# A change to a kernel

A Trainium2 kernel in raw Bass. Each change is traced through the code before it is run; then its result is given, and at the end why.

## The inputs

From the reference program:

~~~python
D_MODEL = 2048
BATCH = 1
SEQ = 256
DEPTH = 1
MEM_LEN = 256
EPS = 1e-6
NEG_INF = -1e30
ROPE_THETA = 500000.0
Q_BLOCK = 128
DA_HEADS = 8
DA_DK = 64
DA_DV = 2 * DA_DK
NSA_HEADS = 16
NSA_GROUPS = 4
NSA_HPG = NSA_HEADS // NSA_GROUPS
NSA_DK = 64
CMP_LEN = 32
CMP_STRIDE = 16
CMP_HIDDEN = 128
SEL_LEN = 64
SEL_TOPK = 16
WINDOW = 512
FORCE_BONUS = 100.0
ROPE_DIM = DA_DK // 4
X_HEADS = 4
X_DH = 128
PEER_HEADS = 8
PEER_NKEYS = 128
PEER_EXPERTS = PEER_NKEYS * PEER_NKEYS
PEER_DQ = 256
PEER_TOPK = 16
PEER_CHUNK = 128
SPLIT_SIZES = (DA_HEADS * 2 * DA_DK, DA_HEADS * 2 * DA_DK, DA_HEADS * DA_DV,
               NSA_HEADS * NSA_DK, 6 * NSA_GROUPS * NSA_DK, NSA_HEADS * 3, 2 * D_MODEL)
IN_COLS = sum(SPLIT_SIZES)
SPLIT_POINTS = [int(o) for o in np.cumsum(SPLIT_SIZES)[:-1]]
kernel_name = 'hybrid_diffattn_nsa_peer_block'
~~~

The reference program's inputs, by name, type and shape:

~~~text
x: float32 [1, 256, 2048]
mem: float32 [1, 256, 2048]
positions: int32 [1, 256]
norm_mix_g: float32 [1, 2048]
w_in: float32 [1, 2048, 9776]
da_lambda_q1: float32 [1, 64]
da_lambda_k1: float32 [1, 64]
da_lambda_q2: float32 [1, 64]
da_lambda_k2: float32 [1, 64]
da_subln_g: float32 [1, 128]
nsa_cmp_pos: float32 [1, 32, 64]
nsa_cmpk_w1: float32 [1, 2048, 128]
nsa_cmpk_w2: float32 [1, 128, 64]
nsa_cmpv_w1: float32 [1, 2048, 128]
nsa_cmpv_w2: float32 [1, 128, 64]
w_branch_da: float32 [1, 1024, 2048]
w_branch_nsa: float32 [1, 1024, 2048]
w_out: float32 [1, 2048, 2048]
norm_x_g: float32 [1, 2048]
norm_mem_g: float32 [1, 2048]
w_xq: float32 [1, 2048, 512]
w_xkv: float32 [1, 2048, 1024]
w_xo: float32 [1, 512, 2048]
norm_ffn_g: float32 [1, 2048]
peer_wq: float32 [1, 2048, 2048]
peer_keys1: float32 [1, 128, 128]
peer_keys2: float32 [1, 128, 128]
peer_u: float32 [1, 16384, 2048]
peer_v: float32 [1, 16384, 2048]
norm_final_g: float32 [2048]
~~~

## The kernel

This version passes the check below. Parts that the changes do not touch are left out, as marked.

~~~python
import math
from contextlib import ExitStack
import numpy as np
import concourse.bass as bass
from concourse import mybir
# ... lines 6 to 12 stand in the diff
P = 128
D = 2048
S = 256
C = S // P
KT = D // P
# ... lines 18 to 26 stand in the diff
N_H, N_G, N_DK = 16, 4, 64
ZQ, ZK, ZV, NQ, NKV = 0, 1024, 2048, 3072, 4096
QKV_COLS = NKV + 6 * N_G * N_DK
NG_COLS = N_H * 3
# ... lines 31 to 36 left out
CMP_LEN, CMP_STRIDE = 32, 16
N_CMP = (S - CMP_LEN) // CMP_STRIDE + 1
X_H, X_DH = 4, 128
# ... lines 40 to 43 left out
HK = KS * NW // HW
HP = PIECES // 2
T_KV, T_QKV, T_NG, T_BG, T_BR, T_WO, T_XQ, T_XO, T_PQ = 0, 2, 13, 14, 22, 26, 30, 31, 32
# ... lines 47 to 53 stand in the diff
G_MIX, G_X2, G_QX = (G_OT + n for n in (8, 16, 24))
G_OX, G_X3, G_H0T, G_H0S = ((G_QX + n, G_QX + m) for n, m in ((2, 9), (3, 10), (7, 14), (8, 15)))
G_H1T, G_H1S = G_QX + 16, G_QX + 17
GQ = G_H1S + 1 - 4
T_CMP = T_QKV + K_CMP // NW
# ... lines 59 to 63 left out
XO_BANK = (4, 5, 4, 5, 6, 7, 1, 0)
# ... lines 65 to 78 left out
RES_KB = 157
# ... lines 80 to 87 left out
        self.eng, self.sem, self.n, self.var, self.per = eng, sem, 0, None, 0
# ... lines 89 to 93 left out
        self.var, self.per, self.first = var, per, self.n
# ... lines 95 to 98 left out
def block_program(nc, x, mem, positions, norm_mix_g, w_in, lq1, lk1, lq2, lk2, subln_g, cmp_pos, ck1, ck2,
# ... lines 100 to 102 left out
    with ctx:
        def sb(name, shape, dt=F32):
            return ctx.enter_context(nc.sbuf_tensor(name, shape, dt))
        def sem(name):
            return ctx.enter_context(nc.semaphore(name))
# ... lines 108 to 110 left out
        def at_kb(name, kb, shape, dt=F32):
            return nc.alloc_sbuf_tensor_at(name, shape, dt, offset=origin + int(kb * KB))
        wraw = at_kb("wraw", 0, [P, WR, KS, NW])
        gfin = at_kb("gfin", 0, [P, D])
        wq = at_kb("wq", 0, [P, 8, KS, NW])
        wb = at_kb("wb", 48, [P, 8, KS, NW])
# ... lines 117 to 129 stand in the diff
        xn3_t = at_kb("xn3", RES_KB + 16, [P, C, D])
        xn3 = xn3_t[:, :, :]
# ... lines 132 to 134 left out
        xn = gates_flat[:, 0:C * D].rearrange("p (c d) -> p c d", c=C)
        mn = gates_flat[:, C * D:].rearrange("p (c d) -> p c d", c=C)
# ... lines 137 to 140 left out
        gmem, gmix, square_a = (big[:, n * D:(n + 1) * D] for n in (1, 2, 3))
# ... lines 142 to 155 left out
        xsT = arena[:, 0:2048].rearrange("p (t g s) -> p t g s", t=2, g=N_G)
        blk = arena[:, 2048:2048 + 2 * 960].rearrange("p (t l g n) -> p t l g n", t=2, l=CMP_LEN // 2, g=N_G)
# ... lines 158 to 174 left out
        kxT = sb("kxT", [P, X_H, S])
# ... lines 176 to 182 left out
        posT = sb("posT", [P, CMP_LEN])
# ... lines 184 to 192 left out
        ssq = sb("ssq", [P, 12])
# ... lines 194 to 238 left out
        B = [psum[:, n * NW:(n + 1) * NW] for n in range(8)]
# ... lines 240 to 243 left out
        x_landed = [sem(f"x_landed{q}") for q in range(4)]
        gmix_landed = [sem(f"gmix_landed{q}") for q in range(4)]
        small_landed, w1_landed, gx_landed, h_landed = map(sem, ("small_landed", "w1_landed", "gx_landed", "h_landed"))
# ... lines 247 to 254 stand in the diff
        nacc_free = [sem(f"nacc_free{c}") for c in range(C)]
        tp_ready = [sem(f"tp_ready{b}") for b in range(2)]
        tp_free = [sem(f"tp_free{b}") for b in range(2)]
        consts_ready, sq_done, ms_done, rstd_done, xn_done = map(sem, ("consts_ready", "sq_done", "ms_done", "rstd_done", "xn_done"))
        dve_steps, act_steps, pool_steps = map(sem, ("dve_steps", "act_steps", "pool_steps"))
        angle_ready, sin_done, rope_done = map(sem, ("angle_ready", "sin_done", "rope_done"))
        lam_in, lam_exp = sem("lam_in"), sem("lam_exp")
        cmp_staged, blk_ready, hid_ready, hid_done, cmp_ready, cmp_done = map(sem, ("cmp_staged", "blk_ready", "hid_ready", "hid_done", "cmp_ready", "cmp_done"))
# ... lines 263 to 267 left out
        subln_sq, subln_ms, subln_rstd, subln_done, mix_ready, h_done = map(sem, ("subln_sq", "subln_ms", "subln_rstd", "subln_done", "mix_ready", "h_done"))
# ... lines 269 to 300 left out
        def _(sp):
            def mem_quarter(q):
                cols = slice(q * NW, (q + 1) * NW)
                sp.dma_start(mn[:, :, cols], mem_v[:, :, cols]).then_inc(mem_landed[q], 16)
                if q:
                    sp.dma_start(gmem[:, cols], norm_mem_g[0][cols].partition_broadcast(P)).then_inc(gmem_landed[q], 16)
            def x_quarter(q):
                cols = slice(q * NW, (q + 1) * NW)
# ... lines 309 to 315 stand in the diff
                for n in range(PIECES):
# ... lines 317 to 329 left out
            first = T_CMP + 1 - T_QKV
# ... lines 331 to 359 left out
            def xo_piece(i):
                sp.dma_start(raw_pieces[i], xo[i % 2][:, :, i // 2 * NW:(i // 2 + 1) * NW]).then_inc(wq_landed[i], 16)
            def raw_piece(g):
                s = raw_slot(g)
                if g < 2 * HP:
                    src = pq_heads[g % HP][:, :, g // HP * HW:(g // HP + 1) * HW]
                    dst = head_wide(raw_pieces[s])
                else:
                    tile, n = 1 + (g - 2 * HP) // PIECES, g % PIECES
                    src = pq[n][:, :, tile * NW:(tile + 1) * NW]
                    dst = raw_pieces[s]
                sp.dma_start(dst, src).then_inc(wq_landed[s], 16)
            for n in range(PIECES):
                load(n, T_XQ, xq[n])
# ... lines 374 to 384 stand in the diff
            for g in range(HP, 2 * HP):
                raw_piece(g)
            sp.wait_ge(ev_done, 48 + X_H + 1)
# ... lines 388 to 574 left out
        def _(pe):
# ... lines 576 to 585 left out
            def transposes(n, tiles):
                bank = tp_begin(n)
# ... lines 588 to 606 stand in the diff
                        last.then_inc(acc0_ready if bank == 0 else nacc0_ready, 1)
            def quarter_evacuated(base, q):
# ... lines 609 to 646 left out
            for t in range(2):
                for c in range(C):
                    transposes(G_CMP + 2 * t + c, [(twice[:, t, c, g, :, :].rearrange("p h d -> p (h d)"), g * P) for g in range(N_G)])
# ... lines 650 to 667 stand in the diff
                pe.wait_ge(blk_ready, t + 1)
                for l in range(CMP_LEN // 2):
                    last = nc.tensor.matmul(B[5 + t][:, 0:60], w1[:, t, l, :], blk[:, t, l, :, :].rearrange("p g n -> p (g n)"),
# ... lines 671 to 785 left out
            def output_transposes(q):
                first = (ZQ, NQ)[q // 2]
# ... lines 788 to 790 left out
                elif q == 2:
                    pe.wait_ge(ev_done, 48 + 1)
                for c in range(C):
# ... lines 794 to 802 stand in the diff
                    pe.wait_ge(tp_free[c], i + (G_X2 // 2 + 1))
                    for t in range(4):
                        last = nc.tensor.transpose(B[2 + c][:, t * P:(t + 1) * P], stage_a[:, c, t * P:(t + 1) * P], ident[:, :])
                    last.then_inc(tp_ready[c], 1)
# ... lines 807 to 831 left out
            with pe.Fori(1, N_WO) as i:
                for n in range(PIECES):
                    if n == MIX_AFTER:
                        x2_transposes(i - 1)
# ... lines 836 to 850 stand in the diff
                    last.then_inc(acc0_ready, 1)
# ... lines 852 to 865 stand in the diff
            def XS(v):
# ... lines 867 to 873 left out
            def XV(v):
                hp, a, bank = v % 2, x_at[v % 2], B[5 if v == 1 else 7]
# ... lines 876 to 881 left out
            def xo_pass(p, ks=range(X_H)):
                c, n = p // X_H, p % X_H
                dst = B[XO_BANK[p]]
# ... lines 885 to 989 left out
            def v_slot(u, c, j, first=False, final=False):
# ... lines 991 to 993 left out
                for n in range(4):
# ... lines 995 to 1010 stand in the diff
            evacuated(G_QX + 1)
            for c in range(C):
                pe.wait_ge(acc_free[c], T_XQ + 2)
# ... lines 1014 to 1078 left out
        def _(act):
            A = nc.scalar.activation
# ... lines 1081 to 1087 stand in the diff
                    act.wait_ge(sq_done, count)
                A(junk, src, ACT.Square, accum_out=dst).then_inc(sq_done, 1)
# ... lines 1090 to 1113 stand in the diff
                else:
                    act.wait_ge(w_used, tile * PIECES + (PIECES + WR))
            def copy_acc(c, tile, acc, dst, norm):
                acc_wait(c, tile, acc)
                act.wait_ge(rstd_done, norm_count(norm, c))
                A(dst, B[c], ACT.Copy, scale=rstd[:, 2 * norm + c:2 * norm + c + 1]).then_inc(acc_free[c], 1)
# ... lines 1120 to 1161 stand in the diff
                qkv_tile(i)
            for t in range(2):
                for c in range(C):
# ... lines 1165 to 1179 stand in the diff
                act.wait_ge(hid_ready, t + 1)
                A(hid[:, t, :], B[5 + t][:, 0:60], ACT.Gelu).then_inc(hid_done, 1)
            act.wait_ge(rhalf_ready, 1)
            for c in range(C):
                act.wait_ge(tp_ready[c], G_NG // 2 + 1)
                A(gn[:, c, :], B[2 + c][:, 0:NG_COLS], ACT.Tanh, scale=rhalf[:, c:c + 1]).then_inc(tp_free[c], 1)
            act.wait_ge(cmp_ready, 1)
            A(kcT[:, :], B[7][0:64, 0:60], ACT.Copy).then_inc(cmp_done, 1)
# ... lines 1188 to 1193 stand in the diff
                for m in range(2):
                    last = A(Pr[x][:, u % 2, m * nk:(m + 1) * nk], Sc[x][:, u % 2, m * nk:(m + 1) * nk], ACT.Exp,
# ... lines 1196 to 1208 left out
            with act.Fori(0, N_G) as g:
                for j in range(2):
                    step = g * 2 + j
# ... lines 1212 to 1215 left out
                    if j == 0:
                        act.wait_ge(kT_ready, g + 1)
                        A(kT, B[5][:, 0:S], ACT.Copy).then_inc(kT_free, 1)
                    act.wait_ge(nqT_ready, step + 1)
# ... lines 1220 to 1293 stand in the diff
                act.sem_inc(act_steps, 2)
# ... lines 1295 to 1430 left out
        def _(dve):
# ... lines 1432 to 1445 left out
            def mean_square(n, c, count):
                dve.wait_ge(sq_done, count)
                k = 2 * n + c
                V.tensor_scalar(msq[:, k:k + 1], ssq[:, k:k + 1], 1.0 / D, EPS, ALU.mult, ALU.add).then_inc(ms_done, 1)
            def mean_squares_h(n, cs=(0, 1)):
                first = 4 + 4 * (n - 2)
# ... lines 1452 to 1454 left out
                for c in cs:
                    dve.wait_ge(sq_done, first + 3 + c)
                    k = 2 * n + c
                    V.scalar_tensor_tensor(out=msq[:, k:k + 1], in0=ssq_b[:, k:k + 1], scalar=1.0 / D, in1=msq[:, k:k + 1],
                                           op0=ALU.mult, op1=ALU.add).then_inc(ms_done, 1)
            def gain_quarter(src, dst, gain, q):
# ... lines 1461 to 1480 stand in the diff
                gain_quarter(mn, mng, gmem, q)
            def x_gain(q):
# ... lines 1483 to 1517 stand in the diff
                                 inv[:, :].unsqueeze(1).broadcast_to([P, C, ROPE_HALF]), ALU.mult))
            link(V.tensor_scalar(rope[:, 0, :, :], rope[:, 1, :, :], 1.0 / (2 * math.pi), MAGIC, ALU.mult, ALU.add))
# ... lines 1520 to 1536 left out
            def rotate(c, first, n, room):
# ... lines 1538 to 1545 left out
                link(V.tensor_tensor(t[3], x1, ss, ALU.mult))
# ... lines 1547 to 1575 stand in the diff
                    for first, n in parts:
# ... lines 1577 to 1585 stand in the diff
            dve.wait_ge(lam_exp, 1)
            link(V.tensor_tensor(lamb[:, 4:5], lamb[:, 3:4], lamb[:, 2:3], ALU.subtract))
# ... lines 1588 to 1600 left out
            with dve.Fori(0, N_G) as g:
                link.loop(g, ATT_STEPS)
                for j in range(2):
                    step = g * 2 + j
                    U = [g * 12 + (6 * j + u) for u in range(6)]
                    def SM(u):
                        c = u % 2
                        softmax_in(U[u], u, (c + 1) * P, causal[:, P:2 * P] if c == 0 else causal[:, :])
                    def difference(u):
                        dve.wait_ge(exp_done, U[u] + 1 + LAG)
                        nk = (u + 1) * P
                        p0, p1 = Pr[0][:, u, 0:nk], Pr[0][:, u, nk:2 * nk]
                        link(V.reciprocal(rec[:, 0:2], sums[:, u, 1:3]))
                        V.tensor_scalar(coef[:, 0:1], rec[:, 1:2], neg_lam, None, ALU.mult)
                        link(V.tensor_scalar(p0, p0, rec[:, 0:1], None, ALU.mult))
                        V.scalar_tensor_tensor(out=p0, in0=p1, scalar=coef[:, 0:1], in1=p0, op0=ALU.mult, op1=ALU.add).then_inc(da_ready, 1)
                    def EV(u):
                        c = u % 2
                        dve.wait_ge(pv_ready, U[u] + 1 + LAG)
                        if u < 2:
                            out_u = z[:, c, bass.ds(g * 256 + (ZQ + 128 * j), 128)]
                            V.tensor_copy(out_u, B[7][:, 0:P]).then_inc(ev_done, 1)
                            dve.wait_ge(ev_done, U[u] + 2)
                            V.scalar_tensor_tensor(out=tmp3[:, 0:P], in0=out_u, scalar=1.0, in1=out_u, op0=ALU.mult, op1=ALU.mult,
                                                   accum_out=ms2[:, 0, c:c + 1]).then_inc(subln_sq, 1)
                            if c == 1:
                                dve.wait_ge(subln_sq, step * 2 + 2)
                                V.tensor_scalar(ms2[:, 1, :], ms2[:, 0, :], 1.0 / DA_DV, EPS, ALU.mult, ALU.add).then_inc(subln_ms, 1)
                            return
                        t = u // 2 - 1
                        link(V.tensor_copy(sums[:, u, 0:1], csum[:, 2 * c + t:2 * c + t + 1]))
                        link(V.reciprocal(rec[:, 2:5], sums[:, u, 0:3]))
                        link(V.tensor_tensor(coef[:, 1:4], rec[:, 2:5], gn[:, c, bass.ds(g * 12 + (6 * j + 3 * t), 3)], ALU.mult))
                        tv = tmp3[:, :].rearrange("p (b d) -> p b d", b=3)
                        link(V.tensor_tensor(tv, B[7][:, 0:3 * N_DK].rearrange("p (b d) -> p b d", b=3),
                                             coef[:, 1:4].unsqueeze(2).broadcast_to([P, 3, N_DK]), ALU.mult))
                        V.reduce_sum(z[:, c, bass.ds(g * 256 + (NQ + 128 * j + 64 * t), 64)],
                                     tmp3[:, :].rearrange("p (b d) -> p d b", b=3), axis=AX.X).then_inc(ev_done, 1)
                    def head_norm():
                        dve.wait_ge(subln_rstd, step + 1)
                        for c in range(C):
                            out_u = z[:, c, bass.ds(g * 256 + (ZQ + 128 * j), 128)]
                            V.scalar_tensor_tensor(out=out_u, in0=out_u, scalar=ms2[:, 2, c:c + 1], in1=subg[:, :],
                                                   op0=ALU.mult, op1=ALU.mult).then_inc(subln_done, 1)
                    def compressed_in():
                        dve.wait_ge(cs_ready, step + 1)
                        dve.wait_ge(pcT_ready, step)
                        for c in range(C):
                            last = V.scalar_tensor_tensor(out=cs[:, c, :, :], in0=B[7][:, 30 * c:30 * c + 30].rearrange("p (t n) -> p t n", t=2),
                                                          scalar=ATT_SCALE, in1=cm_add[:, c, :].unsqueeze(1).broadcast_to([P, 2, N_CMP]),
                                                          op0=ALU.mult, op1=ALU.add)
                        last.then_inc(cs_free, 1)
                        dve.wait_ge(cs_free, step + 1)
                        flat = cs[:, :, :, :].rearrange("p c t n -> p (c t) n")
                        link(V.reduce_max(cmx[:, :], flat, axis=AX.X))
                        V.tensor_tensor(flat, flat, cmx[:, :].unsqueeze(2).broadcast_to([P, 4, N_CMP]), ALU.subtract).then_inc(cm_ready, 1)
                    def compressed_out():
                        dve.wait_ge(cexp_done, step + 1)
                        flat = cs[:, :, :, :].rearrange("p c t n -> p (c t) n")
                        link(V.reduce_sum(csum[:, :], flat, axis=AX.X))
# ... lines 1661 to 1679 stand in the diff
                    else:
                        dve.wait_ge(w_used, i * PIECES + (T_BR * PIECES + 4 + WR))
# ... lines 1682 to 1690 stand in the diff
                    else:
                        dve.wait_ge(w_used, i * PIECES + ((T_BR + 1) * PIECES + WR))
                        dve.wait_ge(mix_ready, i * 2 + 1)
                    V.scalar_tensor_tensor(out=half_mix, in0=gates[:, c, bass.ds(i * NW + D, NW)], scalar=1.0, in1=B[4 + c],
                                           op0=ALU.add, op1=ALU.mult).then_inc(nacc_free[c], 1)
# ... lines 1696 to 1706 stand in the diff
                        dve.wait_ge(acc0_ready, i + (T_WO + 1))
                    else:
                        dve.wait_ge(w_used, i * PIECES + ((T_WO + 1) * PIECES + WR))
                    hv = h[:, c, bass.ds(i * NW, NW)]
                    V.scalar_tensor_tensor(out=hv, in0=B[c], scalar=0.5, in1=hv, op0=ALU.mult, op1=ALU.add).then_inc(acc_free[c], 1)
                for c in range(C):
# ... lines 1713 to 1743 stand in the diff
                dve.wait_ge(pv_ready, 48 + v + 1 + LAG)
                link(V.reciprocal(rec[:, 2 * v:2 * v + 2], sums[:, v, 1:3]))
                V.tensor_tensor(ox[:, c, 256 * hp:256 * hp + 256].rearrange("p (m d) -> p m d", m=2), bank[:, 0:256].rearrange("p (m d) -> p m d", m=2),
                                rec[:, 2 * v:2 * v + 2].unsqueeze(2).broadcast_to([P, 2, P]), ALU.mult).then_inc(ev_done, 1)
# ... lines 1748 to 2020 left out
~~~

## The check

Each version is built for the chip and then run in the instruction-level simulator with its race detector on. The run must end, and the outputs must be finite and agree with the reference within bounds. A version can fail by a data race, a semaphore race, a deadlock, NaN or inf, wrong values, a read of memory that it has not written, or a refusal by the build. The simulator fills memory that was never written with NaN and refuses most reads of bytes that still belong to an earlier tile. The race detector takes semaphore waits and drains, with what follows from them, as order. Queue order serves between TensorE's matmuls and transposes, except in the row-tile case below; on another engine it does not order a compute instruction's write after an earlier compute instruction's read, whatever the distance. It also counts as data races, when nothing orders them, two engines on one PSUM bank and 32-partition quadrant, reads included; two matmuls from different row tiles of one tiling mode into one bank and quadrant; and two Pool instructions in which different Q7 cores both read or both write the same 16 partitions, the cores being counted from each operand's start partition. A wait on an engine's compute instruction covers its earlier compute instructions. Most reads of SBUF or PSUM bytes last written under another tensor's name are refused, padding included.

## Change 1, to the kernel above

~~~diff
--- before.py
+++ after.py
@@ -6,7 +6,6 @@
 F32 = mybir.dt.float32
 U32 = mybir.dt.uint32
 I32 = mybir.dt.int32
-F32R = mybir.dt.float32r
 ALU = mybir.AluOpType
 ACT = mybir.ActivationFunctionType
 AX = mybir.AxisListType
@@ -18,9 +17,9 @@
 NW = 512
 PIECES = 8
 KS = KT // PIECES
-WR = 4
-AHEAD = 3
+WR = PIECES
 MIX_AFTER = 2
+XQ_BOTH = 4
 EPS = 1e-6
 NEG = -1e30
 DA_H, DA_DK, DA_DV = 8, 64, 128
@@ -47,7 +46,6 @@
 N_TILES = 36
 N_QKV, N_BG, N_BR, N_WO, N_PQ = 11, 8, 4, 4, 4
 A_PQ = T_XO
-H_MEM, H_X, H_OT, H_MIX, H_X2, H_OX, H_X3 = 0, 8, 16, 24, 32, 40, 42
 N_MEM, N_X, N_X2, N_X3 = 0, 8, 16, 24
 G_MEM, G_POS, G_KEYS, G_MK, G_X, G_CMP, G_NG, G_ATT = 0, 8, 9, 10, 12, 20, 24, 26
 G_OT = G_ATT
@@ -117,13 +115,12 @@
         grow_t = at_kb("grow", 40, [P, D])
         product_t = at_kb("product", 32, [P, D])
         product = product_t[:, :]
-        ws = at_kb("ws", 16, [P, WR, 2, KS, NW], F32R)
-        xr = at_kb("xr", 48, [P, 2, KT, S], F32R)
+        xr = at_kb("xr", 48, [P, KT, S])
         v_ring_t = at_kb("v_ring", 48, [P, RING, D])
         v_ring = v_ring_t[:, :, :]
         big = at_kb("big", 80, [P, BIG])
-        orr = at_kb("orr", RES_KB, [P, 2, KT, S], F32R)
-        xr2 = at_kb("xr2", 80 + 32, [P, 2, KT, S], F32R)
+        orr = at_kb("orr", RES_KB, [P, KT, S])
+        xr2 = at_kb("xr2", 80 + 32, [P, KT, S])
         mng_t = at_kb("mng", 48, [P, C, D])
         att = at_kb("att", RES_KB, [P, 6144])
         h = at_kb("h", RES_KB, [P, C, D])
@@ -247,8 +244,7 @@
         rhalf_ready = sem("rhalf_ready")
         grow_landed, gfin_landed, out_landed = map(sem, ("grow_landed", "gfin_landed", "out_landed"))
         w_landed = [sem(f"w_landed{r}") for r in range(WR)]
-        w_hi, w_split, w_used = sem("w_hi"), sem("w_split"), sem("w_used")
-        hi_done = sem("hi_done")
+        w_used = sem("w_used")
         acc0_ready = sem("acc0_ready")
         nacc0_ready = sem("nacc0_ready")
         acc_free = [sem(f"acc_free{c}") for c in range(C)]
@@ -309,7 +305,7 @@
                 sp.dma_start(xn[:, :, cols], x_v[:, :, cols]).then_inc(x_landed[q], 16)
                 sp.dma_start(gmix[:, cols], norm_mix_g[0][cols].partition_broadcast(P)).then_inc(gmix_landed[q], 16)
             def load(n, tile, src, cols=NW):
-                sp.wait_ge(w_split, tile * PIECES + (n + 1))
+                sp.wait_ge(w_used, tile * PIECES + (n + 1))
                 sp.dma_start(wraw[:, n % WR, :, 0:cols], src).then_inc(w_landed[n % WR], 16)
             kv, wi = pieces_of(w_xkv[0]), pieces_of(w_in[0])
             for t in range(2):
@@ -374,11 +370,8 @@
             sp.wait_ge(w_used, T_XQ * PIECES + WR)
             for g in range(HP):
                 raw_piece(g)
-            for i in range(WR):
-                sp.wait_ge(w_split, T_XQ * PIECES + WR + i + 1 + WR)
-                xo_piece(i)
-            for i in range(WR, PIECES):
-                sp.wait_ge(w_used, T_XQ * PIECES + WR + (i - WR) // 2 + 1 + WR)
+            for i in range(PIECES):
+                sp.wait_ge(w_used, T_XQ * PIECES + WR + i + 1)
                 xo_piece(i)
             sp.wait_ge(w_used, T_XO * PIECES + WR)
             sp.dma_start(grow, norm_ffn_g[0].partition_broadcast(P)).then_inc(grow_landed, 16)
@@ -588,19 +581,15 @@
                 pe.sem_inc(pe_turns, 1)
                 transpose_all(bank, tiles).then_inc(tp_ready[n % 2], 1)
             def part(tile, acc, n, lhs, bank=0, first=0, final=PIECES - 1, cols=NW, groups=None):
-                pe.wait_ge(w_split, tile * PIECES + (n + 1 + WR))
+                pe.wait_ge(w_landed[n], tile * 16 + 16)
                 for c in range(C):
                     if groups is not None:
                         evacuated(groups + c)
                     if n == first:
                         pe.wait_ge((acc_free if bank == 0 else nacc_free)[c], acc + 1)
                     for k in range(KS):
-                        hi, lo = (lhs[:, t, (n - first) * KS + k, c * P:(c + 1) * P] for t in range(2))
-                        w_h, w_l = (ws[:, n % WR, t, k, 0:cols] for t in range(2))
-                        dst = B[bank + c][:, 0:cols]
-                        nc.tensor.matmul(dst, hi, w_h, start=(n == first and k == 0), stop=False)
-                        nc.tensor.matmul(dst, hi, w_l, start=False, stop=False)
-                        last = nc.tensor.matmul(dst, lo, w_h, start=False, stop=(n == final and k == KS - 1))
+                        last = nc.tensor.matmul(B[bank + c][:, 0:cols], lhs[:, (n - first) * KS + k, c * P:(c + 1) * P], wraw[:, n, k, 0:cols],
+                                                start=(n == first and k == 0), stop=(n == final and k == KS - 1))
                     if c == C - 1:
                         last.then_inc(w_used, 1)
                     elif n == final:
@@ -650,18 +639,14 @@
             for tile in range(T_CMP + 2, T_NG):
                 whole(tile, xr)
             for n in range(PIECES):
-                pe.wait_ge(w_split, T_NG * PIECES + n + 1 + WR)
+                pe.wait_ge(w_landed[n], T_NG * 16 + 16)
                 if n == 0:
                     pe.wait_ge(acc_free[0], T_NG + 1)
                 for k in range(KS):
                     kk = n * KS + k
-                    w_h, w_l = (ws[:, n % WR, t, k, 0:NG_COLS] for t in range(2))
-                    dst = B[0][0:NG_COLS, 0:S]
-                    nc.tensor.matmul(dst, w_h, xr[:, 0, kk, :], start=(kk == 0), stop=False)
-                    before = nc.tensor.matmul(dst, w_h, xr[:, 1, kk, :], start=False, stop=False)
-                    last = nc.tensor.matmul(dst, w_l, xr[:, 0, kk, :], start=False, stop=(kk == KT - 1))
-                if n == PIECES - 1:
-                    before.then_inc(acc0_ready, 1)
+                    last = nc.tensor.matmul(B[0][0:NG_COLS, 0:S], wraw[:, n, k, 0:NG_COLS], xr[:, kk, :], start=(kk == 0), stop=(kk == KT - 1))
+                    if n == PIECES - 1 and k == 0:
+                        last.then_inc(acc0_ready, 1)
                 last.then_inc(w_used, 1)
             pe.wait_ge(w1_landed, 16 * PIECES)
             for t in range(2):
@@ -794,9 +779,9 @@
                     transposes(G_OT + 2 * q + c, [(z[:, c, first + (4 * (q % 2) + t) * P:first + (4 * (q % 2) + t + 1) * P], t * P) for t in range(4)])
             def branch_part(i, n, groups=None):
                 if n < 4:
-                    part(i + T_BR, i + T_BR, n, orr[:, :, 0:8, :], final=3, groups=groups)
+                    part(i + T_BR, i + T_BR, n, orr[:, 0:8, :], final=3, groups=groups)
                 else:
-                    part(i + T_BR, i, n, orr[:, :, 8:16, :], bank=4, first=4, groups=groups)
+                    part(i + T_BR, i, n, orr[:, 8:16, :], bank=4, first=4, groups=groups)
             def x2_transposes(i):
                 for c in range(C):
                     pe.wait_ge(xn_done, i * 2 + (N_X2 + c + 1))
@@ -836,15 +821,12 @@
                     part(i + T_WO, i + T_WO, n, xr)
             def xq_piece(n, c):
                 if c == 0:
-                    pe.wait_ge(w_split, T_XQ * PIECES + (n + 1 + WR))
+                    pe.wait_ge(w_landed[n], T_XQ * 16 + 16)
                 if n == 0:
                     pe.wait_ge(acc_free[c], T_XQ + 1)
                 for k in range(KS):
-                    x_h, x_l = (xr2[:, t, n * KS + k, c * P:(c + 1) * P] for t in range(2))
-                    w_h, w_l = (ws[:, n % WR, t, k, :] for t in range(2))
-                    nc.tensor.matmul(B[c], x_h, w_h, start=(n == 0 and k == 0), stop=False)
-                    nc.tensor.matmul(B[c], x_h, w_l, start=False, stop=False)
-                    last = nc.tensor.matmul(B[c], x_l, w_h, start=False, stop=(n == PIECES - 1 and k == KS - 1))
+                    last = nc.tensor.matmul(B[c], xr2[:, n * KS + k, c * P:(c + 1) * P], wraw[:, n, k, :],
+                                            start=(n == 0 and k == 0), stop=(n == PIECES - 1 and k == KS - 1))
                 if c == 1:
                     last.then_inc(w_used, 1)
                 elif n == PIECES - 1:
@@ -852,14 +834,14 @@
             def qx_transposes(c):
                 pe.wait_ge(act_steps, 5 + 2 * c)
                 transposes(G_QX + c, [(stage_b[:, c, t * P:(t + 1) * P], t * P) for t in range(X_H)])
-            for n in range(WR):
+            for n in range(XQ_BOTH):
                 if n == MIX_AFTER:
                     x2_transposes(3)
                 if n % 2 == 0:
                     quarter_evacuated(G_X2, n // 2)
                 for c in range(C):
                     xq_piece(n, c)
-            for n in range(WR, PIECES):
+            for n in range(XQ_BOTH, PIECES):
                 if n % 2 == 0:
                     quarter_evacuated(G_X2, n // 2)
                 xq_piece(n, 0)
@@ -995,16 +977,16 @@
                     last = nc.tensor.matmul(V_BANKS[c][n], diag[:, r, :], v_ring[:, r, n * NW:(n + 1) * NW],
                                             start=(first and j == 0), stop=(final and j == PK - 1))
                 last.then_inc(v_used, 1)
-            xq_piece(WR, 1)
-            xq_piece(WR + 1, 1)
+            xq_piece(XQ_BOTH, 1)
+            xq_piece(XQ_BOTH + 1, 1)
             qx_transposes(0)
-            xq_piece(WR + 2, 1)
+            xq_piece(XQ_BOTH + 2, 1)
             pe.wait_ge(sc_free, 48 + LAG)
             for c in range(C):
                 pe.wait_ge(nacc_free[c], 1 + N_BR)
             evacuated(G_QX)
             XS(0), XS(1)
-            xq_piece(WR + 3, 1)
+            xq_piece(XQ_BOTH + 3, 1)
             XT(0), XT(1), XV(0)
             qx_transposes(1)
             XV(1)
@@ -1081,7 +1063,6 @@
             for q in (tp_free[0], tp_free[1], acc_free[0], acc_free[1], at_ready):
                 act.sem_inc(q, 1)
             act.sem_inc(exp_done, LAG)
-            act.sem_inc(w_split, WR)
             act.sem_inc(w_used, WR)
             def squares(count, dst, src, junk):
                 if count:
@@ -1090,24 +1071,13 @@
             def squares_h(n, c, last):
                 squares(4 + 4 * (n - 2) + 2 * last + c, (ssq_b if last else ssq)[:, 2 * n + c:2 * n + c + 1],
                         h[:, c, D - NW:D] if last else h[:, c, 0:D - NW], square_b[:, 0:NW] if last else square_b[:, 0:D - NW])
-            def hi(n, tile, cols=NW):
-                q = n + AHEAD
-                act.wait_ge(w_landed[q % WR], tile * (16 * PIECES // WR) + 16 * (q // WR + 1))
-                act.wait_ge(w_used, tile * PIECES + (q + 1))
-                A(ws[:, q % WR, 0, :, 0:cols], wraw[:, q % WR, :, 0:cols], ACT.Copy).then_inc(w_hi, 1)
-            def next_cols(n, cols, following):
-                return cols if n + AHEAD < PIECES else following
             nc.scalar.dma_start(gmem[:, 0:NW], norm_mem_g[0][0:NW].partition_broadcast(P)).then_inc(gmem_landed[0], 16)
             act.wait_ge(consts_ready, 1)
             A(warm[:, :], ident[:, 0:1], ACT.Square)
-            def evac_hi(n, number, dst):
-                act.wait_ge(tp_ready[n % 2], n // 2 + 1)
-                A(dst, four(n), ACT.Copy).then_inc(hi_done, 1)
             def four(n):
                 return B[2 + n % 2].rearrange("p (t s) -> p t s", t=4)
-            def quarter_hi(base, q, dst):
-                for c in range(C):
-                    evac_hi(base + 2 * q + c, 0, dst[:, 0, 4 * q:4 * q + 4, c * P:(c + 1) * P])
+            def quarter_0(base, q, dst):
+                evac(base + 2 * q, dst[:, 4 * q:4 * q + 4, 0:P], four(base + 2 * q))
             def acc_wait(c, tile, acc):
                 if c == 0:
                     act.wait_ge(acc0_ready, acc + 1)
@@ -1120,42 +1090,28 @@
             def evac(n, dst, src):
                 act.wait_ge(tp_ready[n % 2], n // 2 + 1)
                 A(dst, src, ACT.Copy).then_inc(tp_free[n % 2], 1)
-            hi(-3, 0)
-            quarter_hi(G_MEM, 0, orr)
-            hi(-2, 0)
-            quarter_hi(G_MEM, 1, orr)
-            hi(-1, 0)
-            for k in range(PIECES - 1):
-                hi(k, T_KV)
-                if k in (1, 3):
-                    quarter_hi(G_MEM, 2 + k // 2, orr)
-                if k in (4, 5):
-                    squares(k - 4, ssq[:, k - 4:k - 3], mn[:, k - 4, :], square_a)
+            for q in range(4):
+                quarter_0(G_MEM, q, orr)
+            for c in range(C):
+                squares(c, ssq[:, c:c + 1], mn[:, c, :], square_a)
             for c in range(C):
                 copy_acc(c, T_KV, T_KV, stage_a[:, c, :], 0)
-            hi(PIECES - 1, T_KV)
             for c in range(C):
                 act.wait_ge(acc_free[c], 2)
                 act.sem_inc(act_steps, 1)
-            for k in range(PIECES):
-                hi(k, T_KV + 1)
-                if k == 1:
-                    for c in range(C):
-                        evac(G_MK + c, kxT[:, :, c * P:(c + 1) * P], four(G_MK + c))
-                if 2 <= k < 6:
-                    quarter_hi(G_X, k - 2, xr)
-                if k in (3, 4):
-                    for q in range(4):
-                        act.wait_ge(x_landed[q], 16)
-                    squares(2 + k - 3, ssq[:, 2 + k - 3:3 + k - 3], xn[:, k - 3, :], square_a)
+            for c in range(C):
+                evac(G_MK + c, kxT[:, :, c * P:(c + 1) * P], four(G_MK + c))
+            for q in range(4):
+                quarter_0(G_X, q, xr)
+                act.wait_ge(x_landed[q], 16)
+            for c in range(C):
+                squares(2 + c, ssq[:, 2 + c:3 + c], xn[:, c, :], square_a)
             for c in range(C):
                 copy_acc(c, T_KV + 1, T_KV + 1, vmem[:, c, :], 0)
             act.wait_ge(angle_ready, 1)
             A(rope[:, 4, :, :], rope[:, 2, :, :], ACT.Sin)
             A(rope[:, 5, :, :], rope[:, 3, :, :], ACT.Sin).then_inc(sin_done, 1)
             def qkv_tile(i):
-                for n in range(PIECES):
-                    hi(n, i + T_QKV)
                 for c in range(C):
                     copy_acc(c, i + T_QKV, i + T_QKV, z[:, c, bass.ds(i * NW, NW)], 1)
             with act.Fori(0, T_CMP + 2 - T_QKV) as i:
@@ -1165,15 +1121,10 @@
                     n = G_CMP + 2 * t + c
                     evac(n, xsT[:, t, :, c * P:(c + 1) * P], four(n))
             for last in range(T_CMP + 2 - T_QKV, N_QKV):
-                for n in range(PIECES):
-                    hi(n, T_QKV + last, next_cols(n, NW, NG_COLS) if last == N_QKV - 1 else NW)
                 for c in range(C):
                     copy_acc(c, T_QKV + last, T_QKV + last, z[:, c, last * NW:(last + 1) * NW], 1)
-            for n in range(PIECES):
-                hi(n, T_NG, next_cols(n, NG_COLS, NW))
             acc_wait(1, T_NG, T_NG)
             A(gnT[:, :], B[0][0:NG_COLS, 0:S], ACT.Copy).then_inc(acc_free[0], 1)
-            act.sem_inc(acc_free[1], 1)
             act.wait_ge(acc_free[0], T_NG + 2)
             act.sem_inc(act_steps, 1)
             for t in range(2):
@@ -1188,6 +1139,8 @@
             A(vc[:, :], B[7][0:N_CMP, 64:320], ACT.Copy).then_inc(cmp_done, 1)
             act.wait_ge(lam_in, 1)
             A(lamb[:, 2:4], lamb[:, 0:2], ACT.Exp).then_inc(lam_exp, 1)
+            act.wait_ge(rope_done, 2)
+            act.sem_inc(acc_free[1], 1)
             def exps(U, u, nk, x=0):
                 act.wait_ge(nm_ready, U + 1)
                 act.wait_ge(pt_ready, U + 1)
@@ -1220,74 +1173,46 @@
                     A(nqT, B[2].rearrange("p (t s) -> p t s", t=2), ACT.Copy).then_inc(nqT_free, 1)
                     nt = [1, 2, 2, 4, 2, 4]
                     nks = [P, 2 * P] * 3
-                    tile = step + T_BG
                     exps(U[0], 0, nks[0])
                     exps(U[1], 1, nks[1])
-                    hi(0, tile)
                     copy_pt(U[0], 0, nt[0])
-                    hi(1, tile)
                     exps(U[2], 2, nks[2])
                     copy_pt(U[1], 1, nt[1])
                     act.wait_ge(cm_ready, step + 1)
                     A(cs[:, :, :, :].rearrange("p c t n -> p (c t n)"), cs[:, :, :, :].rearrange("p c t n -> p (c t n)"), ACT.Exp).then_inc(cexp_done, 1)
-                    hi(2, tile)
                     exps(U[3], 3, nks[3])
                     copy_pt(U[2], 2, nt[2])
-                    hi(3, tile)
                     act.wait_ge(pcT_ready, step + 1)
                     A(pcT, B[6][0:N_CMP].rearrange("p (t s) -> p t s", t=2), ACT.Copy).then_inc(pcT_free, 1)
                     exps(U[4], 4, nks[4])
                     copy_pt(U[3], 3, nt[3])
-                    hi(4, tile)
                     exps(U[5], 5, nks[5])
                     copy_pt(U[4], 4, nt[4])
-                    hi(5, tile)
                     copy_pt(U[5], 5, nt[5])
-                    hi(6, tile)
-                    hi(7, tile)
                     for c in range(C):
                         acc_wait(c, step + T_BG, step + T_BG)
                         A(gates[:, c, bass.ds(g * 1024 + 512 * j, NW)], B[c], ACT.Tanh, scale=rhalf[:, c:c + 1]).then_inc(acc_free[c], 1)
-            def mix_hi(i):
-                for c in range(C):
-                    act.wait_ge(tp_ready[c], i + (G_MIX // 2 + 1))
-                    A(xr[:, 0, bass.ds(i * 4, 4), c * P:(c + 1) * P], four(c), ACT.Copy).then_inc(hi_done, 1)
-            for n in range(PIECES):
-                if n < 4:
-                    quarter_hi(G_OT, n, orr)
-                hi(n, T_BR)
+            def mix_0(i):
+                act.wait_ge(tp_ready[0], i + (G_MIX // 2 + 1))
+                A(xr[:, bass.ds(i * 4, 4), 0:P], four(0), ACT.Copy).then_inc(tp_free[0], 1)
+            for q in range(4):
+                quarter_0(G_OT, q, orr)
             with act.Fori(1, N_BR) as i:
-                for n in range(PIECES):
-                    if n == MIX_AFTER:
-                        mix_hi(i - 1)
-                    hi(n, i + T_BR)
-            for n in range(PIECES):
-                if n == MIX_AFTER:
-                    mix_hi(N_BR - 1)
-                hi(n, T_WO)
-            def x2_hi(i):
-                for c in range(C):
-                    act.wait_ge(tp_ready[c], i + (G_X2 // 2 + 1))
-                    A(xr2[:, 0, bass.ds(i * 4, 4), c * P:(c + 1) * P], four(c), ACT.Copy).then_inc(hi_done, 1)
+                mix_0(i - 1)
+            mix_0(N_BR - 1)
+            def x2_0(i):
+                act.wait_ge(tp_ready[0], i + (G_X2 // 2 + 1))
+                A(xr2[:, bass.ds(i * 4, 4), 0:P], four(0), ACT.Copy).then_inc(tp_free[0], 1)
             with act.Fori(1, N_WO - 1) as i:
-                for n in range(PIECES):
-                    if n == MIX_AFTER:
-                        x2_hi(i - 1)
-                    hi(n, i + T_WO)
-            for n in range(PIECES):
-                if n == MIX_AFTER:
-                    x2_hi(N_WO - 2)
-                hi(n, T_WO + N_WO - 1)
-                if n in (3, 5):
-                    act.wait_ge(h_done, 2 * N_WO - 2)
-                    squares_h(2, n // 4, False)
-            for n in range(PIECES - AHEAD):
-                if n == MIX_AFTER:
-                    x2_hi(N_WO - 1)
-                hi(n, T_XQ)
-                if n in (3, 4):
-                    act.wait_ge(h_done, 2 * N_WO - 1 + n - 3)
-                    squares_h(2, n - 3, True)
+                x2_0(i - 1)
+            x2_0(N_WO - 2)
+            act.wait_ge(h_done, 2 * N_WO - 2)
+            for c in range(C):
+                squares_h(2, c, False)
+            x2_0(N_WO - 1)
+            for c in range(C):
+                act.wait_ge(h_done, 2 * N_WO - 1 + c)
+                squares_h(2, c, True)
             def x_query(c):
                 copy_acc(c, T_XQ, T_XQ, stage_b[:, c, :], 2)
                 act.wait_ge(acc_free[c], T_XQ + 2)
@@ -1461,20 +1386,10 @@
                 cols = slice(q * NW, (q + 1) * NW)
                 for c in range(C):
                     V.tensor_tensor(dst[c][:, cols], src[:, c, cols], gain[:, cols], ALU.mult).then_inc(xn_done, 1)
-            def lo(n, tile, cols=NW):
-                q = n + AHEAD
-                dve.wait_ge(w_hi, tile * PIECES + (q + 1))
-                V.tensor_tensor(ws[:, q % WR, 1, :, 0:cols], wraw[:, q % WR, :, 0:cols], ws[:, q % WR, 0, :, 0:cols].bitcast(F32),
-                                ALU.subtract).then_inc(w_split, 1)
-            def next_cols(n, cols, following):
-                return cols if n + AHEAD < PIECES else following
-            def evac_lo(n, number, pair):
-                dve.wait_ge(hi_done, number + 1)
-                V.tensor_tensor(pair[1], B[2 + n % 2].rearrange("p (t s) -> p t s", t=4), pair[0].bitcast(F32),
-                                ALU.subtract).then_inc(tp_free[n % 2], 1)
-            def quarter_lo(base, number, dst, q):
-                for c in range(C):
-                    evac_lo(base + 2 * q + c, number + 2 * q + c, [dst[:, t, 4 * q:4 * q + 4, c * P:(c + 1) * P] for t in range(2)])
+            def quarter_1(base, q, dst):
+                n = base + 2 * q + 1
+                dve.wait_ge(tp_ready[1], n // 2 + 1)
+                V.tensor_copy(dst[:, 4 * q:4 * q + 4, P:S], B[3].rearrange("p (t s) -> p t s", t=4)).then_inc(tp_free[1], 1)
             def mem_gain(q):
                 dve.wait_ge(mem_landed[q], 16)
                 dve.wait_ge(gmem_landed[q], 16)
@@ -1483,35 +1398,20 @@
                 dve.wait_ge(x_landed[q], 16)
                 dve.wait_ge(gmix_landed[q], 16)
                 gain_quarter(xn, xg, gmix, q)
-            mem_gain(0)
-            lo(-3, 0)
-            quarter_lo(G_MEM, H_MEM, orr, 0)
-            mem_gain(1)
-            lo(-2, 0)
-            quarter_lo(G_MEM, H_MEM, orr, 1)
-            lo(-1, 0)
-            mem_gain(2)
-            for n in range(PIECES):
-                lo(n, T_KV)
-                if n in (1, 3):
-                    quarter_lo(G_MEM, H_MEM, orr, 2 + n // 2)
-                if n == 0:
-                    mem_gain(3)
-                if n == 6:
-                    for c in range(C):
-                        mean_square(0, c, 1 + c)
-                if n == 7:
-                    x_gain(0)
+            for q in range(4):
+                mem_gain(q)
+                quarter_1(G_MEM, q, orr)
+            for c in range(C):
+                mean_square(0, c, 1 + c)
+            x_gain(0)
             dve.wait_ge(tp_ready[0], G_POS // 2 + 1)
             V.tensor_copy(posT[:, :], B[2][:, 0:CMP_LEN]).then_inc(tp_free[0], 1)
             dve.wait_ge(tp_ready[1], G_KEYS // 2 + 1)
             V.tensor_copy(keysT[:, :, :].rearrange("p t n -> p (t n)"), B[3][:, 0:2 * P]).then_inc(tp_free[1], 1)
-            for n in range(PIECES):
-                lo(n, T_KV + 1)
-                if n < 3:
-                    x_gain(n + 1)
-                if 2 <= n < 6:
-                    quarter_lo(G_X, H_X, xr, n - 2)
+            for q in range(4):
+                if q < 3:
+                    x_gain(q + 1)
+                quarter_1(G_X, q, xr)
             dve.wait_ge(small_landed, 16 * N_SMALL)
             link(V.tensor_copy(rope[:, 0, :, 0], pos_i[:, :]))
             link(V.tensor_tensor(rope[:, 1, :, :], rope[:, 0, :, 0:1].broadcast_to([P, C, ROPE_HALF]),
@@ -1547,29 +1447,19 @@
                 V.tensor_tensor(x1, t[0], t[1], ALU.subtract)
                 link(V.tensor_tensor(x2, t[2], t[3], ALU.add))
             dve.wait_ge(sin_done, 1)
-            done = 0
             for tiles, parts, room in ((4, [(ZQ, 32)], rot), (8, [(NQ, 16)], rot), (9, [(K_CMP, 4)], rot), (11, [(K_SEL, 4), (K_WIN, 4)], rot_b)):
-                with dve.Fori(0, tiles - done - (tiles == N_QKV)) as i:
-                    for n in range(PIECES):
-                        lo(n, i + (T_QKV + done))
                 if tiles == N_QKV:
-                    for n in range(PIECES):
-                        lo(n, T_QKV + N_QKV - 1, next_cols(n, NW, NG_COLS))
-                        if n in (1, 4):
-                            t = n // 4
-                            for c in range(C):
-                                dve.wait_ge(tp_free[c], (G_CMP + 2 * t + c) // 2 + 2)
-                            for odd in range(2):
-                                rows = slice(64 * odd, 64 * odd + 64)
-                                for lh in range(2):
-                                    seen = xsT[rows, t, :, 16 * lh:16 * lh + 240].rearrange("p g (n l o) -> p o l g n", o=2, l=8)[:, odd]
-                                    place = posT[rows, 16 * lh:16 * lh + 16].rearrange("p (l o) -> p o l", o=2)[:, odd]
-                                    last = V.tensor_tensor(blk[rows, t, 8 * lh:8 * lh + 8, :, :], seen,
-                                                           place.unsqueeze(2).unsqueeze(3).broadcast_to([64, 8, N_G, N_CMP]), ALU.add)
-                            last.then_inc(blk_ready, 1)
-                    for n in range(PIECES - AHEAD):
-                        lo(n, T_NG, NG_COLS)
-                done = tiles
+                    for t in range(2):
+                        for c in range(C):
+                            dve.wait_ge(tp_free[c], (G_CMP + 2 * t + c) // 2 + 2)
+                        for odd in range(2):
+                            rows = slice(64 * odd, 64 * odd + 64)
+                            for lh in range(2):
+                                seen = xsT[rows, t, :, 16 * lh:16 * lh + 240].rearrange("p g (n l o) -> p o l g n", o=2, l=8)[:, odd]
+                                place = posT[rows, 16 * lh:16 * lh + 16].rearrange("p (l o) -> p o l", o=2)[:, odd]
+                                last = V.tensor_tensor(blk[rows, t, 8 * lh:8 * lh + 8, :, :], seen,
+                                                       place.unsqueeze(2).unsqueeze(3).broadcast_to([64, 8, N_G, N_CMP]), ALU.add)
+                        last.then_inc(blk_ready, 1)
                 for c in range(C):
                     dve.wait_ge(acc_free[c], T_QKV + tiles + 1)
                 for c in range(C):
@@ -1577,9 +1467,6 @@
                         rotate(c, first, n, room)
                 if K_CMP // NW < tiles:
                     dve.sem_inc(rope_done, 1)
-                if tiles == N_QKV:
-                    for n in range(PIECES - AHEAD, PIECES):
-                        lo(n, T_NG, NW)
             for c in range(C):
                 dve.wait_ge(tp_free[c], G_NG // 2 + 2)
                 link(V.tensor_scalar(gn[:, c, :], gn[:, c, :], 0.5, 0.5, ALU.mult, ALU.add))
@@ -1661,19 +1548,16 @@
                         for c in range(C):
                             last = V.tensor_tensor(cs[:, c, :, :], cs[:, c, :, :], cm_mul[:, c, :].unsqueeze(1).broadcast_to([P, 2, N_CMP]), ALU.mult)
                         last.then_inc(cp_ready, 1)
-                    tile = step + T_BG
-                    SM(0), SM(1), difference(0), compressed_in(), difference(1), lo(0, tile), SM(2), lo(1, tile)
-                    EV(0), SM(3), lo(2, tile), EV(1), compressed_out(), SM(4), lo(3, tile)
-                    SM(5), EV(2), lo(4, tile), EV(3), lo(5, tile), head_norm(), EV(4), lo(6, tile), lo(7, tile), EV(5)
+                    SM(0), SM(1), difference(0), compressed_in(), difference(1), SM(2)
+                    EV(0), SM(3), EV(1), compressed_out(), SM(4)
+                    SM(5), EV(2), EV(3), head_norm(), EV(4), EV(5)
                 link.end(N_G)
             def branch_tile(i):
-                for c in range(C):
-                    for n in range(2 * c, 2 * c + 2):
-                        if isinstance(i, int):
-                            quarter_lo(G_OT, H_OT, orr, n)
-                        elif n == MIX_AFTER:
-                            mix_lo(i - 1)
-                        lo(n, i + T_BR)
+                if isinstance(i, int):
+                    for q in range(4):
+                        quarter_1(G_OT, q, orr)
+                else:
+                    mix_1(i - 1)
                 for c in range(C):
                     if c == 0:
                         dve.wait_ge(acc0_ready, i + (T_BR + 1))
@@ -1682,9 +1566,6 @@
                     dve.wait_ge(tp_ready[c], i + G_MIX // 2)
                     V.scalar_tensor_tensor(out=stage_a[:, c, :], in0=gates[:, c, bass.ds(i * NW, NW)], scalar=1.0, in1=B[c],
                                            op0=ALU.add, op1=ALU.mult).then_inc(acc_free[c], 1)
-                    lo(4 + c, i + T_BR)
-                for n in range(6, PIECES):
-                    lo(n, i + T_BR)
                 for c in range(C):
                     if c == 0:
                         dve.wait_ge(nacc0_ready, i + 1)
@@ -1696,11 +1577,9 @@
                     dve.wait_ge(nacc_free[c], i + 2)
                     dve.wait_ge(acc_free[c], i + (T_BR + 2))
                     V.tensor_tensor(stage_a[:, c, :], stage_a[:, c, :], half_mix, ALU.add).then_inc(mix_ready, 1)
-            def mix_lo(i):
-                for c in range(C):
-                    dve.wait_ge(hi_done, i * 2 + (H_MIX + c + 1))
-                    V.tensor_tensor(xr[:, 1, bass.ds(i * 4, 4), c * P:(c + 1) * P], B[2 + c].rearrange("p (t s) -> p t s", t=4),
-                                    xr[:, 0, bass.ds(i * 4, 4), c * P:(c + 1) * P].bitcast(F32), ALU.subtract).then_inc(tp_free[c], 1)
+            def mix_1(i):
+                dve.wait_ge(tp_ready[1], i + (G_MIX // 2 + 1))
+                V.tensor_copy(xr[:, bass.ds(i * 4, 4), P:S], B[3].rearrange("p (t s) -> p t s", t=4)).then_inc(tp_free[1], 1)
             def residual(i):
                 for c in range(C):
                     if c == 0:
@@ -1713,31 +1592,20 @@
                     dve.wait_ge(acc_free[c], i + (T_WO + 2))
                     dve.sem_inc(h_done, 1)
                     V.tensor_tensor(stage_a[:, c, :], h[:, c, bass.ds(i * NW, NW)], gx[:, bass.ds(i * NW, NW)], ALU.mult).then_inc(xn_done, 1)
-            def x2_lo(i):
-                for c in range(C):
-                    dve.wait_ge(hi_done, i * 2 + (H_X2 + c + 1))
-                    V.tensor_tensor(xr2[:, 1, bass.ds(i * 4, 4), c * P:(c + 1) * P], B[2 + c].rearrange("p (t s) -> p t s", t=4),
-                                    xr2[:, 0, bass.ds(i * 4, 4), c * P:(c + 1) * P].bitcast(F32), ALU.subtract).then_inc(tp_free[c], 1)
+            def x2_1(i):
+                dve.wait_ge(tp_ready[1], i + (G_X2 // 2 + 1))
+                V.tensor_copy(xr2[:, bass.ds(i * 4, 4), P:S], B[3].rearrange("p (t s) -> p t s", t=4)).then_inc(tp_free[1], 1)
             branch_tile(0)
             with dve.Fori(1, N_BR) as i:
                 branch_tile(i)
-            for n in range(PIECES):
-                if n == MIX_AFTER:
-                    mix_lo(N_BR - 1)
-                lo(n, T_WO)
+            mix_1(N_BR - 1)
             dve.wait_ge(h_landed, 16)
             dve.wait_ge(gx_landed, 16)
             residual(0)
             with dve.Fori(1, N_WO) as i:
-                for n in range(PIECES):
-                    if n == MIX_AFTER:
-                        x2_lo(i - 1)
-                    lo(n, i + T_WO)
+                x2_1(i - 1)
                 residual(i)
-            for n in range(PIECES - AHEAD):
-                if n == MIX_AFTER:
-                    x2_lo(N_WO - 1)
-                lo(n, T_XQ)
+            x2_1(N_WO - 1)
             mean_squares_h(2)
             def XEV(v):
                 c, hp, bank = v // 2, v % 2, B[5 if v == 1 else 7]
~~~

### Trace

1. Hunks in order.
 - F32R, AHEAD and H_* go; WR becomes 8 and XQ_BOTH is 4.
 - `ws` is removed. `xr`, `orr` and `xr2` become [P, KT, S] fp32.
 - w_hi, w_split and hi_done go.
 - SP `load` waits on w_used, and the `xo_piece` waits are rewritten.
 - PE `part`, the NG tile and `xq_piece` use one fp32 matmul each on `wraw`, after w_landed[n].
 - ACT presets w_used only, loses `hi`, and evacuates bank 2 alone. The acc_free[1] increment moves behind rope_done.
 - DVE loses `lo`, and its `quarter_1`, `mix_1` and `x2_1` evacuate bank 3 alone.

2. Space. `wraw` is 8·2·512·4 = 32 KiB, at 0..32. `product` at 32 and `grow` at 40 lie above it. `xr` is 16·256·4 = 16 KiB at 48..64, `xr2` is 112..128, `orr` is 157..173. Each stays inside the region of the old tensors, so nothing grows into a neighbour.

3. Is a slot overwritten while PE reads it? w_used starts at 8. `load` for tile t, piece n waits for 8t+n+1, which is 8t+n-7 real uses.
 - Tile 0, n=0..7: waits 1..8, all met by the preset.
 - Tile 1, n=0: wait 9, so tile 0 piece 0 is used.
 - Tile 30, n=7: wait 248, so 240 uses, tile 29 piece 7.
 The increment sits on the last matmul of c=1, after the c=0 ones, and matmuls complete in program order. The slot is free when refilled.

4. Can a w_landed wait pass early? Each tile loads each slot once, so `tile * 16 + 16` is 16, 32, ..., 496 for slot n. The load of tile t+1 in that slot follows the use of tile t, so one DMA is in flight per semaphore. The full count of 16 is what the Trainium skill requires before data counts as landed.

5. Does SP now block earlier than before? Formerly load (t,n) needed the split of piece 8t+n-4, whose `hi` needed 8t+n-7 uses. The new wait asks for the same number, so the prefetch depth is unchanged. All tile 1 loads need only tile 0 uses, and tile 0 needs only the mem quarters. An x quarter queued behind a tile 1 load therefore cannot form a cycle.

6. Start-up transposes. DVE runs mem_gain(q) and then quarter_1(q); ACT runs quarter_0(q). For q=0..3 the groups are 0..7: even ones go to bank 2 and ACT with tp_free[0], odd ones to bank 3 and DVE with tp_free[1]. Each group still frees its bank once. The bases 0, 12, 26, 34 and 42 are all even, so the fixed B[3] is right. Group q needs only gains already issued. POS, KEYS and MK keep their evacuators. In the quarter groups ACT and DVE never share a bank.

7. `mng` and `xr` share 48 KiB. ACT and DVE write `xr` after tp_ready of the G_X groups. PE is past the mem transposes by then, so the reads of `mng` are complete. x_gain(0) formerly sat behind lo(7). It now follows tp_ready for group 7 and the sq_done waits in mean_square, which order it after the mem transposes, mem_gain and the mem squares. Where `xg` lies is left out; these waits cover `mn`, `mng`, `gmem` and `square_a`.

8. NG tile. acc0_ready is now on n=7, k=0, before the last matmul. Is B[0] read early? ACT uses `acc_wait(1, T_NG, T_NG)`, which waits for w_used 13·8+16 = 120, or 112 real uses, so all eight pieces are done. acc0_ready only keeps its count of 14; BG asks for 15.

9. acc_free[1] after NG. DVE waits for acc_free[1] ≥ 14 for tiles=11: 1 preset plus 13 copies. A sequencer increment may fire before the last copy completes, so an early one could fake the fourteenth. The new place follows `act.wait_ge(rope_done, 2)`. rope_done rises for tiles 9 and 11, both after their acc_free waits, so the count cannot be met wrongly. A cycle? Rotation needs only ACT copies already issued, and `blk` needs the G_CMP evacuations issued before the last tile. Neither waits on later ACT work. PE needs acc_free[1] = 15 only for BG tile 0. It closes.

10. The attention loop loses `lo`. Did it order anything on DVE? EV(3) rewrites `tmp3` read by EV(2)'s reduce_sum. B[7] is reused, and EV(3) waits on pv_ready of the next product into it. PE's wait before that product is not printed, but `lo` waited only on ACT's w_hi and never followed EV(2), so its removal takes away no order there. `coef[:, 0:1]` in difference(1) follows the links in compressed_in. Sc slots are fenced by exp_done: SM(2) follows difference(0), SM(3) follows difference(1). softmax_in's own waits are left out but did not change.

11. Now DVE writes `orr` at 157..173, formerly ACT's part, without hi_done. Could ACT still read `att` there? G_OT transposes follow PE's attention work and ev_done, and EV(5) follows the last probabilities ACT produced. The gate Tanh reads PSUM and writes `gates`. No leftover read in the printed lines is exposed.

12. Branch and WO. mix_0 runs for 0..2 and then 3; mix_1 runs in branch tiles 1..3 and then 3, matching one PE group pair each. `half_mix` for c=1 keeps `mix_ready, i*2+1`; across tiles mix_1(i-1) waits on tp_ready[1], whose transposes follow both mix_ready increments. `stage_a` keeps its tp_ready wait in branch tiles, and in residual(i) x2_1(i-1) covers both transposes since PE completes in order. x2 counts: PE does 0..2 in its loop and 3 at XQ n=2; ACT 0,1 in the loop, then 2 and 3; DVE 0..2, then 3.

13. squares_h keeps the order of its sq_done counts 4..7 and waits for h_done 6, 7, 8. x2_0(3) stands before the last squares and needs only residual(3). No cycle forms. Where `square_b` lies is left out.

14. XQ tail. xo_piece(i) goes to wq slot i, the same 4 KiB as wraw slot i, and waits for 240+8+i+1, so 240+i+1 uses: XQ piece i finished for both c. xq_piece(7, 1) precedes XT and XV. raw_piece before it waits for 240 uses, so `xr` is dead after the WO tiles. `grow` at 40 waits for all of XQ.

15. Operands: fp32 stationary 128 wide, moving 512 or 256 wide, one 2 KiB bank, start on the first and stop on the last. PSUM sources to ACT Copy and DVE tensor_copy are legal. Every `wraw` byte read is written by `load` under that name, NG columns 0:48 included. Full fp32 is no less precise than the split.

16. Weighing: no fault found. The riskiest new access is PE reading `wraw` directly while SP refills it, closed by `sp.wait_ge(w_used, tile * PIECES + (n + 1))` and the w_landed wait. The remaining risk is an unseen alias that `lo` happened to order. The forecast is a pass.

Verdict before the run: it passes the check (chance of passing: 82 in 100).

### Result

The version passed the check. It also gave the right result on a Trainium2 chip.

## Why change 1 passed

A near version failed with a semaphore race:

~~~text
SemaphoreRace: Activation (I-4573) increments semaphore 136:acc_free1 from 14 to 15 and is not ordered after DVE (I-5503)'s wait for it >= 14, which can be met by Activation (I-4570) (incremented it to 14) and also by this update: on hardware the wait may pass after either.
~~~

From that version to this one:

~~~diff
--- before.py
+++ after.py
@@ -1126,5 +1126,4 @@
             acc_wait(1, T_NG, T_NG)
             A(gnT[:, :], B[0][0:NG_COLS, 0:S], ACT.Copy).then_inc(acc_free[0], 1)
-            act.sem_inc(acc_free[1], 1)
             act.wait_ge(acc_free[0], T_NG + 2)
             act.sem_inc(act_steps, 1)
@@ -1141,4 +1140,6 @@
             act.wait_ge(lam_in, 1)
             A(lamb[:, 2:4], lamb[:, 0:2], ACT.Exp).then_inc(lam_exp, 1)
+            act.wait_ge(rope_done, 2)
+            act.sem_inc(acc_free[1], 1)
             def exps(U, u, nk, x=0):
                 act.wait_ge(nm_ready, U + 1)
~~~

The place most easily broken was the bare increment of acc_free[1] after the NG tile. That tile fills only bank 0, so ACT supplies the missing acc_free[1] count by hand. DVE's rotation for `tiles == 11` waits with `dve.wait_ge(acc_free[c], T_QKV + tiles + 1)`, which is 14: one preset and thirteen copies.

In the near version `act.sem_inc(acc_free[1], 1)` followed the `gnT` copy, and no printed line before it made ACT wait for DVE to pass that 14 or for the thirteenth copy to complete. The message says this: Activation takes acc_free1 from 14 to 15, unordered after DVE's wait for 14, which either update can meet. The rule comes from the message. The Trainium skill's page on PSUM gives the hardware ground: a sequencer-only instruction waits for earlier ones to be dispatched, not completed, so the increment could stand in for the thirteenth copy's.

Here the increment follows `act.wait_ge(rope_done, 2)`. DVE raises rope_done under `if K_CMP // NW < tiles`, for tiles 9 and 11, each after its acc_free waits. The second increment therefore proves that the wait for 14 has passed. PE first needs 15 at BG tile 0, and the rotation needs no later ACT work, so no cycle forms.

The trace in hindsight. Step 9 decided it, and correctly: it named the false fourteenth count and the rope_done line that prevents it. Step 13 is incomplete rather than wrong on counts: h_done 6, 7 and 8 recount correctly from 2·4-2, 2·4-1 and 2·4. Step 14's "240 uses" recounts: 30·8+8 less the preset 8. Step 5's "asks for the same number" also holds: the old `hi` for piece 8t+n-4 waited for w_used 8t+n-3, which less its preset of 4 is 8t+n-7 uses, and the new wait for 8t+n+1 less its preset of 8 is the same. Step 10 is false where it says that `lo` never followed EV(2): the old row reads `EV(2), lo(4, tile), EV(3)`, and a wait on that `lo`'s w_split covered EV(2), so its removal did take away an order; the pass shows that nothing needed it. Step 15's stationary width of 128 is false for the NG tile, whose stationary operand is `wraw[:, n, k, 0:NG_COLS]`, 48 wide. Step 1's "evacuates bank 2 alone" is too broad, since ACT still evacuates the G_MK and G_CMP groups from both banks. Steps 7, 10 and 13 rested on left-out lines (`xg`, PE's wait before bank 7, softmax_in, `square_b`), and step 11 on att's unseen readers; the pass settles those doubts for the checker, and the chip run gave the right result.

To carry over. When a change removes work between a semaphore's last real increment and a bare `sem_inc` that keeps its count level, check that a wait or an explicit drain orders the bare increment after every wait for the lower value, or after the increments that those waits count.
